# Adaptive-norm recurrent and Fourier mixing block with 32-expert top-4 MoE

A Trainium2 kernel in Tile, and a series of changes to it. Each change is traced through the code, then its result is given.

The kernel normalises 256 tokens with modulation from `ada` matmuls, runs recurrent, Fourier and merge steps from a scheduled list `seq`, and then a mixture of 32 experts with four chosen per token. Weights stream through the 19-slot pool `rng` by DMA, scratch comes from tags of the pool `tmp`, such as the eight-slot `t2k`, and matmuls write eight PSUM banks. In the expert loop `up` computes the gated activations, `turn` transposes them, and `down` projects them; four `acc` banks collect the combined rows through `add_rows`. Tokens beyond an expert's first slots are handled under `tc.If`, and what remains goes through `block_x` inside `last_slots`. Accesses to tiles are tracked, so reads and writes of one tile keep code order, and a slot passes to a later tile after the earlier one's last access.

## The inputs

The reference program's inputs, by name, type and shape:

~~~text
x: float32 [1, 256, 1024]
c: float32 [1, 1024]
ctx: float32 [1, 256, 1024]
c_ctx: float32 [1024]
w_ada: float32 [1, 1024, 6144]
b_ada: float32 [1, 6144]
norm1: float32 [1, 1024]
w_in: float32 [1, 1024, 4608]
conv_w: float32 [1, 4, 1024]
conv_b: float32 [1, 1024]
gate_a_w: float32 [1, 2, 8, 128, 128]
gate_a_b: float32 [1, 2, 1024]
gate_x_w: float32 [1, 2, 8, 128, 128]
gate_x_b: float32 [1, 2, 1024]
lru_lambda: float32 [1, 2, 1024]
w_fourier: float32 [1, 512, 1024]
w_rnn: float32 [1, 1024, 1024]
w_out: float32 [1, 1024, 1024]
norm2: float32 [1, 1024]
w_router: float32 [1, 1024, 32]
b_router: float32 [1, 32]
w_gu: float32 [1, 32, 1024, 2048]
b_gu: float32 [1, 32, 2048]
w_down: float32 [1, 32, 1024, 1024]
b_down: float32 [1, 32, 1024]
norm_f: float32 [1024]
~~~

## The kernel

This version passes the check below. Parts that the changes do not touch are left out, as marked.

~~~python
import math
from contextlib import ExitStack
import numpy as np
import concourse.bass as bass
import concourse.tile as tile
from concourse import mybir
from concourse._compat import with_exitstack
import concourse._compat as _compat
def _quiet(msg, *args, **kwargs):
    pass
_compat.warn_once_per_call_stack = _quiet
_compat.log.warn_once_per_call_stack = _quiet
F32 = mybir.dt.float32
F32R = mybir.dt.float32r
BF = mybir.dt.bfloat16
I32 = mybir.dt.int32
U32 = mybir.dt.uint32
AF = mybir.ActivationFunctionType
OP = mybir.AluOpType
AX = mybir.AxisListType
ET = mybir.EngineType
P = 128
T = 256
D = 1024
KD = D // P
DF = 512
NE = 32
TOPK = 4
FE = 1024
CAP = 64
SUB = 32
BOTH = 3 * SUB
EPS = 1e-6
ALPHA = 1.702
LIMIT = 7.0
SLOT = 2048
NSLOT = 19
NT2K = 8
CW = 256
LAST = NE
FIRST = 2
BIG = 3e38
LA = 4
WIDTH = 10
LAG = 0.0
ROOM = 3.59
SLACK = 1.55
SPARE = 0
ORDER = "a g0 a R1 a g1 four0 a a M0 four1 R2 g2 G3 G2 g3 a M4 G1 a R3 a g4 M1 g5 G0 M6 a M5 a f0 M2 a g6 g7 M7 M3 a f1 f2 r0 a f3 r1 a a r2 r3 o0 o1 a o2 o3"
KEEP = "179751691773701935118751"
BIAS = 8
HEAD = "ada0 R0 ada1 ada2 ada3 F0 ada4 F1 ada5 ada6 ada7"
STEPS = "p0 s0 l0 R0 p1 n0 s1 l1 p2 s2 l2 F0 p3 mR01 s3 mR02 l3 p4 mF02 F1 s4 mR03 mF03 l4 p5 mR04 s5 p6 mF14 l5 s6 p7 mF05 l6 mF15 s7 mR06 mF06 l7 mF07 mF17 mR07"
SPLIT = {"R0": "APVP", "F0": "VPVP", "F1": "APVP"}
WARM = 10
HEAD_END = 62.0
STEP = {"R": 5.85, "F": 2.95, "g": 2.85, "G": 2.95, "M": 2.95, "f": 2.95, "r": 2.95, "o": 2.95, "four": 2.0, "ada": 1.05}
def order_of(text):
    n = 0
    for w in text.split():
        if w == "a":
            yield "ada", n
            n += 1
        else:
            yield w.rstrip("0123456789"), int(w[-1])
S_C, S_CC, S_N1, S_N2, S_CW, S_CB, S_GA, S_GX, S_LAM, S_END = 0, 8, 16, 24, 32, 64, 72, 88, 104, 120
C_ID, C_UT, C_IO, C_END = 0, 128, 256, 512
B_CH, B_END = 512, 768
N_C = T // 2 + 1
@with_exitstack
def block_kernel(ctx: ExitStack, tc: tile.TileContext, x, cx, small, b_ada, w_ada0, w_ada, w_in, gate_w,
                 w_f, w_r, w_o, w_rt, b_rt, w_gu, b_gu, w_dn, b_dn, nf, c_a, c_b, out):
    nc = tc.nc
    V, S, G, PE = nc.vector, nc.scalar, nc.gpsimd, nc.tensor
    per = ctx.enter_context(tc.tile_pool(name="per", bufs=1))
    tmp = ctx.enter_context(tc.tile_pool(name="tmp", bufs=1))
    rng = ctx.enter_context(tc.tile_pool(name="rng", bufs=NSLOT))
    psp = ctx.enter_context(tc.tile_pool(name="psp", bufs=8, space=bass.MemoryType.PSUM))
    ctx.enter_context(tc.manual_schedule())
    def bank():
        return psp.tile([P, 512], F32, name="bank")
    def t2k(dt=F32):
        return tmp.tile([P, 512], dt, name="t2k", bufs=NT2K)
    def extra(name, shape=(P, 8 * 67)):
        return tmp.tile(list(shape), F32, name=name)
    def square_sum(src, acc):
        junk = tmp.tile([P, src.shape[-1]], BF, name="t2k", bufs=NT2K)
        S.activation(junk, src, AF.Square, accum_out=acc)
# ... lines 89 to 91 left out
    def book(e, cost, after=0.0):
        tf[e] = max(tf[e], now[0], after) + cost
        return tf[e]
    def least(after=0.0, **cost):
        return min(cost, key=lambda e: max(tf[e], now[0], after) + cost[e])
# ... lines 97 to 99 left out
    def slot(name, dt=F32):
        assert free[0] > 0, name
        free[0] -= 1
        t = rng.tile([P, SLOT], dt, name="slot")
        held[name] = t
        return t
    def drop(*names):
        for name in names:
            del held[name]
            free[0] += 1
    def load(name, src, a):
        t = slot(name)
        if a == 0:
            nc.sync.dma_start(out=t[:src.shape[0], :src.shape[1]], in_=src)
        else:
            nc.sync.dma_start(out=t.rearrange("p (a f) -> p a f", a=a) if a > 1 else t, in_=src)
        at[name] = book("D", 2.6, now[0] + 1.5) + 2.0
    def pump(keep=0):
        while todo and free[0] > keep:
            load(*todo.pop(0))
    def get(name, a):
        while name not in held:
            load(*todo.pop(0))
        return held[name].rearrange("p (a f) -> p a f", a=a)
    w_of = {"R": (w_in, 2), "F": (w_in, 0), "G": (w_in, 6), "M": (w_in, 10), "r": (w_r, 0), "o": (w_o, 0)}
    seq = []
    for n, c in order_of(ORDER):
        seq.extend([((n, c), j) for j in range(1 if n in ("g", "four", "ada") else 2)])
    for w in HEAD.split():
        n, c = w.rstrip("0123456789"), int(w[-1])
        if n == "ada":
            todo.append((w, w_ada0[c], 1))
        else:
            todo.append((w, w_of[n][0][w_of[n][1] + c], 1))
    for it, j in seq:
# ... lines 135 to 140 left out
        elif it[0] == "g" and c % 4 == 0:
            todo.append((f"gates{c // 4}", gate_w[c // 4], 1))
        elif it[0] == "ada":
            todo.append((f"ada{8 + c}", w_ada[c // 8, c % 8], 1))
    for e in range(NE + 1):
        if e < NE:
# ... lines 147 to 155 left out
    sm = t2k()[:S_END, :P]
    nc.sync.dma_start(out=sm, in_=small)
    ca = per.tile([P, C_END], F32, name="ca")
    nc.sync.dma_start(out=ca, in_=c_a)
    ident = ca[:, C_ID:C_ID + P]
    before = ca[:, C_UT:C_UT + P]
    iota1 = ca[:, C_IO:C_IO + T]
    xs = per.tile([P, 2, D], F32, name="xs")
    hc = slot("hc").rearrange("p (t d) -> p t d", t=2)
    hx = slot("hx").rearrange("p (t d) -> p t d", t=2)
    for a, src in ((xs, x), (hc, cx)):
        for t in range(2):
            nc.sync.dma_start(out=a[:, t], in_=src[t * P:(t + 1) * P])
    b0 = t2k()[:2 * KD, :P]
    nc.sync.dma_start(out=b0, in_=b_ada[0:4].rearrange("a (b f) -> (a b) f", f=P))
    tf["D"] = 8.0
    pump(10)
    def ada_bias(g):
        b4 = t2k()[:4]
        nc.sync.dma_start(out=b4, in_=b_ada[4 * g:4 * g + 4])
        return b4
    def hilo(hi, lo, src, n, after=0.0):
# ... lines 178 to 184 left out
        cv, cp = 0.08 + 0.00124 * n, 0.45 + 0.0023 * n
        if least(t, V=cv, P=cp + LAG) == "V":
            V.tensor_sub(lo, src, hi)
            return book("V", cv, t)
        G.tensor_sub(lo, src, hi)
        return book("P", cp, t)
    def mm3(p, l, r, start, stop):
        PE.matmul(p, lhsT=l[0], rhs=r[0], start=start, stop=False, skip_group_check=True)
        PE.matmul(p, lhsT=l[0], rhs=r[1], start=False, stop=False, skip_group_check=True)
        PE.matmul(p, lhsT=l[1], rhs=r[0], start=False, stop=stop, skip_group_check=True)
    pt = bank()
    PE.transpose(pt[:, :S_END], sm, ident[:S_END, :S_END])
    smT = per.tile([P, S_END], F32, name="smT")
    V.tensor_copy(smT, pt[:, :S_END])
    sg = tmp.tile([P, 16], F32, name="sg")
    S.activation(sg, smT[:, S_C:S_C + 16], AF.Sigmoid)
    sil = tmp.tile([P, KD, 32], F32, name="ct")
# ... lines 202 to 204 left out
    def rstd_of(ss, n):
        v = tmp.tile([P, 4, 4], F32, name="rs", bufs=3)[:, :, :n]
        V.tensor_scalar(v[:, 0], ss, 0.25 / D, 0.25 * EPS, op0=OP.mult, op1=OP.add)
        S.activation(v[:, 1], v[:, 0], AF.Sqrt)
        V.reciprocal(v[:, 2], v[:, 1])
        for t in range(n):
            V.scalar_tensor_tensor(v[:, 3, t:t + 1], v[:, 2, t:t + 1], v[:, 0, t:t + 1], v[:, 1, t:t + 1],
                                   op0=OP.mult, op1=OP.add)
        V.reciprocal(v[:, 3], v[:, 3])
        return v[:, 3]
    lam = smT[:, S_LAM:S_END]
    sp = per.tile([P, 2, 16], F32, name="sp")
    lw = tmp.tile([P, 4, 16], F32, name="lw")
    def decay():
        G.tensor_scalar(lw[:, 0], lam, -1.0, None, op0=OP.mult)
        V.tensor_tensor(lw[:, 1], lam, lw[:, 0], op=OP.min)
        S.activation(lw[:, 1], lw[:, 1], AF.Exp)
        G.tensor_scalar(lw[:, 2], lw[:, 1], 2.0, None, op0=OP.add)
        V.reciprocal(lw[:, 2], lw[:, 2])
        G.tensor_mul(lw[:, 1], lw[:, 1], lw[:, 2])
        G.tensor_mul(lw[:, 2], lw[:, 1], lw[:, 1])
        G.tensor_scalar(lw[:, 3], lw[:, 2], 1.0 / 19, 1.0 / 17, op0=OP.mult, op1=OP.add)
        for j in (15, 13, 11, 9, 7, 5, 3, 1):
            G.tensor_mul(lw[:, 3], lw[:, 3], lw[:, 2])
            G.tensor_scalar(lw[:, 3], lw[:, 3], 1.0 / j, None, op0=OP.add)
        G.tensor_mul(lw[:, 3], lw[:, 3], lw[:, 1])
        G.tensor_scalar(lw[:, 3], lw[:, 3], 16.0, None, op0=OP.mult)
        G.tensor_scalar(lw[:, 0], lw[:, 0], 0.0, 8.0, op0=OP.max, op1=OP.mult)
        G.tensor_add(sp[:, 1], lw[:, 3], lw[:, 0])
        G.tensor_scalar(sp[:, 0], sp[:, 1], 0.5, None, op0=OP.mult)
        G.tensor_scalar(sp[:, 1], sp[:, 1], -1.0, None, op0=OP.mult)
    decay()
    ss = tmp.tile([P, 4], F32, name="ss", bufs=2)
    S.activation(sg[:, 0:1], sg[:, 0:1], AF.Sqrt)
    for i, src in enumerate((xs[:, 0], xs[:, 1], hc[:, 0], hc[:, 1])):
        if i % 2:
            V.scalar_tensor_tensor(hx[:, 1], src, 1.0, src, op0=OP.mult, op1=OP.mult, accum_out=ss[:, i:i + 1])
# ... lines 242 to 244 left out
    def normed(o):
        for t in range(2):
            S.activation(hx[:, t, o], xs[:, t, o], AF.Copy, scale=rs[:, t:t + 1])
        for t in range(2):
            V.tensor_scalar(hc[:, t, o], hc[:, t, o], rs[:, 2 + t:3 + t], None, op0=OP.mult)
    normed(slice(0, 2 * P))
    def ada_step(p, n, k):
        w = get(f"ada{n}", 4)
        for j in range(4):
            PE.matmul(p[32 * j:32 * j + 32], lhsT=sil[:, k, :], rhs=w[:, j], start=k == 0, stop=False,
                      skip_group_check=True)
        drop(f"ada{n}")
    def ada_end(p, b4, m):
        for j in range(4):
            PE.matmul(p[32 * j:32 * j + 32], lhsT=ident[0:4, j:j + 1].to_broadcast([4, 32]), rhs=b4,
                      start=False, stop=True, skip_group_check=True)
        S.activation(m, p, AF.Copy)
        return m
    def ada_cols(m):
        p = bank()
        for c in range(4):
            PE.transpose(p[:, c * P:(c + 1) * P], m[:, c * P:(c + 1) * P], ident)
        return p.rearrange("p (c v j r) -> p c v j r", c=4, v=2, j=2)
    def ada_row(m, j, dst, scale=1.0):
        p = bank()
        PE.matmul(p, lhsT=ident[:, 32 * j:32 * j + 1].to_broadcast([P, P]), rhs=m, start=True, stop=True)
        S.activation(dst, p, AF.Copy, scale=scale)
    sp_of, bk_of = {}, {}
    def split_half(it, j):
# ... lines 274 to 279 left out
        else:
            raw, key, last = get(f"{n}{c}", KD)[:, 4 * j:4 * j + 4], f"{n}{c}", j
        t = slot(f"{n}{c}s{j}", F32R).rearrange("p (s k f) -> p s k f", s=2, k=4)
        at[it, j] = hilo(t[:, 0], t[:, 1], raw, D, at.get(key, 0.0))
        if n == "f":
# ... lines 285 to 288 left out
    def hparts(k, i, o=0, n=T):
        return [h[:, k, o:o + n] for h in hT[i]]
    def pe_R(c, ks):
        if ks[0] == 0:
            bk_of["R", c] = [bank(), bank()]
        for k in ks:
            t = sp_of[("R", c), k // 4]
            for i in range(2):
                for a in range(2):
                    mm3(bk_of["R", c][i][:, a * T:(a + 1) * T], [t[:, s, k % 4, i * P:(i + 1) * P] for s in range(2)],
                        hparts(k, a), k == 0 and a == 0, k == KD - 1)
    def pe_w(it, j, acts):
        if j == 0:
            bk_of[it] = bank()
        t = sp_of[it, j]
        for k in range(4 * j, 4 * j + 4):
            for i in range(2):
                mm3(bk_of[it][:, i * T:(i + 1) * T], [t[:, s, k % 4, i * P:(i + 1) * P] for s in range(2)], acts(k),
                    k == 0 and i == 0, k == KD - 1)
    def pe_t(it, ks, acts):
        if ks[0] == 0:
            bk_of[it] = bank()
        for k in ks:
            t = sp_of[it, k // 4]
            for i in range(2):
                mm3(bk_of[it][:, i * T:(i + 1) * T], acts(k, i), [t[:, s, k % 4] for s in range(2)],
                    k == 0 and i == 0, k == KD - 1)
    def pe_f(it, j):
        if j == 0:
            bk_of[it] = bank()
        t = sp_of[it, 0]
        for g in range(4):
            mm3(bk_of[it][:, j * T:(j + 1) * T], [t[:, s, g, j * P:(j + 1) * P] for s in range(2)],
                [yTs[:, s, g] for s in range(2)], g == 0 and j == 0, g == 3)
    def two(p):
        return p.rearrange("p (a t) -> p a t", a=2)
    Z, U, A, L, GP, PG = {}, {}, {}, {}, {}, {}
    yl = None
    def tap(j, h):
        return smT[:, S_CW + j * KD + h:S_CW + j * KD + h + 1]
    def conv_z(c):
        ub = per.tile([P, 2, 512], F32, name="row")
# ... lines 331 to 352 left out
    def gate_split(h):
        gw, us = [t2k(F32R), t2k(F32R)], [t2k(F32R), t2k(F32R)]
        key = f"gates{h // 4}"
        t = hilo(gw[0], gw[1], get(key, 4)[:, h % 4], 512, at[key])
        if h % 4 == 3:
            drop(key)
        at[("g", h), 0] = max(t, hilo(us[0], us[1], U[h], 512, at["u", h]))
        GP[h] = gw, us
    def pe_gates(h):
        gw, us = GP.pop(h)
        PG[h] = []
        for d in range(2):
            for i in range(2):
                p = bank()
                o = (2 * i + d) * P
                mm3(p, [g[:, o:o + P] for g in gw], us, True, True)
                PG[h].append(p)
# ... lines 370 to 381 left out
    def lru_decay(h):
        l = L[h]
        for d in range(2):
            c = d * KD + h
            S.activation(A[h][:, d], l[:, 0, d], AF.Exp, scale=sp[:, 1, c:c + 1])
            S.activation(l[:, 0, d], l[:, 0, d], AF.Tanh, scale=sp[:, 0, c:c + 1])
            at["d", h] = book("A", 1.45 if d or h % 2 else 2.7)
            V.scalar_tensor_tensor(l[:, 1, d], A[h][:, d], 1.0, l[:, 1, d], op0=OP.add, op1=OP.mult)
            at["b", h, d] = book("V", 1.06, at["d", h])
    def lru_sqrt(c):
        for h in (2 * c, 2 * c + 1):
            S.activation(L[h][:, 0], L[h][:, 0], AF.Sqrt)
            at["s", h] = book("A", 1.05 if h % 2 else 2.35)
# ... lines 395 to 453 left out
    def merge_slot(i):
        if i not in mg:
            mg[i] = slot(f"mg{i}").rearrange("p (k t) -> p k t", k=KD)
        return mg[i]
# ... lines 458 to 460 left out
    def add(level, needs, engines, f, *args):
        units.append((level, len(at) + len(units), needs, engines, f, args))
        units.sort(key=lambda u: u[0])
    def slots_of(f):
        return 2 if f is ys_part and not ysp else 1 if f is lru_out and yl is None else 0
    def run_unit(force=False):
        for u in units:
            if all(k in at and (force or at[k] <= now[0] + SLACK) for k in u[2]) \
                    and (force or min(tf[e] for e in u[3]) < now[0] + ROOM and free[0] >= slots_of(u[4])):
                units.remove(u)
                u[4](*u[5])
                return True
        return False
    ada_p, ada_b = {}, {}
    g1b = None
    mod2 = per.tile([P, 2, KD], F32, name="mod2")
    wrt = tmp.tile([P, KD, NE], F32, name="gw")
    ss2 = tmp.tile([P, 2, 4], F32, name="ss2")
    pl = []
    def tokens(k, t):
        return hparts(k, 1, t * P, P)
    def x_half(k):
        return hparts(k, 1)
    def pre(it, j):
        n, c = it
        if n == "g":
            gate_split(c)
        elif n in w_of or n == "f":
            split_half(it, j)
    def mid(it, j):
# ... lines 491 to 509 left out
        elif n == "ada":
# ... lines 511 to 515 left out
            if k == KD - 1:
                m = per.tile([P, 512], F32, name="m2") if g == 2 else t2k()
# ... lines 518 to 621 left out
    ones = per.tile([P, P], F32, name="ones")
    V.memset(ones, 1.0)
    lb = per.tile([P, NE], F32, name="lb")
    bt = per.tile([3 * NE, 2 * FE], BF, name="bt")
    sel = per.tile([3 * NE, NE], BF, name="sel")
    brt = per.tile([1, NE], F32, name="brt")
    iota0 = per.tile([P, NE], F32, name="iota0")
    V.tensor_scalar(iota0, iota1[:, :NE], -1.0, None, op0=OP.add)
    def bias_load():
        raw = slot("bias")
        at["bias"] = book("D", 2.5) + 2.0
        for g in range(3):
            nc.sync.dma_start(out=raw[g * NE:(g + 1) * NE], in_=b_gu)
        V.tensor_add(sel, ident[:3 * NE, :NE], ident[:3 * NE, NE:2 * NE])
        V.tensor_add(sel, sel, ident[:3 * NE, 2 * NE:3 * NE])
# ... lines 637 to 649 left out
    def router_tables():
        p = bank()
        for k in range(KD):
            PE.matmul(p[:, :NE], lhsT=mod2[:, 0, k:k + 1].to_broadcast([P, P]), rhs=wrt[:, k, :],
                      start=k == 0, stop=False)
        PE.matmul(p[:, :NE], lhsT=ones[0:1, :], rhs=brt, start=False, stop=True)
        V.tensor_copy(lb, p[:, :NE])
        V.tensor_mul(wrt, wrt, mod2[:, 1].unsqueeze(2).to_broadcast([P, KD, NE]))
    def residual(c, p):
        s = slice(c * CW, (c + 1) * CW)
        q = t2k()
        for t in range(2):
            V.tensor_mul(q[:, t * T:(t + 1) * T], p[:, t], g1b[c // 2][:, (c % 2) * CW:(c % 2 + 1) * CW])
            V.tensor_add(xs[:, t, s], xs[:, t, s], q[:, t * T:(t + 1) * T])
            square_sum(xs[:, t, s], ss2[:, t, c:c + 1])
# ... lines 665 to 686 left out
    def small_tiles():
        return 4 * len(GP) + len(az) + 2 * (g1b is not None) + any(g not in (0, 2) and not done_ada[g] for g in ada_p)
    def may_pre(it):
        return it[0] != "g" or at.get(("u", it[1]), 1e9) <= now[0] + 1.0 and small_tiles() + 4 < NT2K
    done_ada = {1: False, 2: False}
    banks = [0]
    def banks_of(s):
        (n, c), j = s
        return {"R": 2, "g": 4, "four": 2}.get(n, 1) * (j == 0) if n != "ada" else (c % 8 == 0) + 2 * (c % 8 == 7)
# ... lines 696 to 709 left out
    sel2 = tmp.tile([P, 2], F32, name="sel2")
    V.tensor_reduce(sel2, ident.rearrange("p (j r) -> p r j", j=4)[:, :2], op=OP.add, axis=AX.X)
    mod = per.tile([P, 2, 2, KD], F32, name="mod")
    def warm(n):
        p = bank()
        for _ in range(n):
            PE.matmul(p[:, :P], lhsT=ident, rhs=ident, start=True, stop=True)
    bc = tmp.tile([P, 2 * KD], F32, name="bc")
# ... lines 718 to 749 left out
    def low(c):
        v = hp.pop(c)
        for a in range(2):
            V.tensor_sub(hT[a][1][:, c], v[:, a * T:(a + 1) * T], hT[a][0][:, c])
    hp = {}
    hT = []
    for j in range(2):
        hT.append([slot(f"hT{j}{s}", F32R).rearrange("p (k t) -> p k t", k=KD) for s in "hl"])
    heads = [(w[0], int(w[-1])) for w in SPLIT]
    n_of = dict.fromkeys(heads, 0)
    def head_mm(it, c):
        ks = range(n_of[it], c + 1)
        n_of[it] = c + 1
        if it[0] == "R":
            pe_R(it[1], ks)
        else:
            pe_t(it, ks, tokens)
    n_heads = len(heads)
    for w in STEPS.split():
# ... lines 769 to 780 left out
        else:
            raw = get(w, KD)
            for j in range(2):
                t = sp_of[(n, c), j] = slot(f"{w}s{j}", F32R).rearrange("p (s k f) -> p s k f", s=2, k=4)
                a, b = SPLIT[w][2 * j:2 * j + 2]
                if a == "A":
# ... lines 787 to 794 left out
    drop("hc", "hx")
    now[0] = HEAD_END
    ft = slot("ft")
    nc.sync.dma_start(out=ft[:, :B_END], in_=c_b)
    zf = ft[:, B_END:B_END + D].rearrange("p (t f) -> p t f", t=2)
    for it in heads:
# ... lines 801 to 803 left out
    banks[0] = 0
    nc.sync.dma_start(out=wrt, in_=w_rt.rearrange("(k p) e -> p k e", p=P))
    nc.sync.dma_start(out=brt, in_=b_rt)
    left = list(seq)
    made = set()
    def prepare(n, force=False):
        for s in left[:n]:
            if s not in made and (force or may_pre(s[0]) and free[0] > SPARE):
                assert s[0][0] != "g" or small_tiles() + 4 < NT2K, s
                pre(*s)
                made.add(s)
    def ripe(s):
        return (s in made or s[0][0] in ("four", "ada")) and all(at.get(k, 1e9) <= now[0] + SLACK for k in needs(*s))
    while left:
        pump(int(KEEP[(len(seq) - len(left)) * len(KEEP) // len(seq)]))
        got = set()
        for s in left[:WIDTH]:
            if s[0] not in got and (s[0][0] not in got or s[0][0] not in ("g", "r", "o", "f", "four", "ada")) and ripe(s):
                break
            got.update((s[0], s[0][0]))
# ... lines 824 to 846 left out
        if pending:
            post(*pending.pop(0))
        now[0] += STEP[it[0]]
        pending.append((it, j))
        if it[0] == "o":
# ... lines 852 to 858 left out
    g2b = per.tile([P, D], F32, name="row")
# ... lines 860 to 866 left out
    lg = per.tile([P, 2, NE + TOPK], F32, name="lg")
    G.memset(lg[:, :, NE:], -BIG)
    v8 = per.tile([P, 2, 8], F32, name="v8")
    mr = per.tile([P, 2, NE + TOPK], F32, name="mr")
    msk = per.tile([P, 2, NE], F32, name="msk")
    wts = per.tile([P, 2, NE], F32, name="wts")
    pos = per.tile([P, 2, NE], F32, name="pos")
    ex = per.tile([P, 2, 4], F32, name="ex")
    sq = tmp.tile([P, 2], F32, name="sq")
# ... lines 876 to 885 left out
    for t in range(2):
        V.match_replace(out=mr[:, t], in_to_replace=v8[:, t], in_values=lg[:, t], imm_value=BIG)
    V.tensor_scalar(msk, mr[:, :, :NE], BIG, None, op0=OP.is_equal)
    PE.matmul(p[:, :NE], lhsT=before, rhs=msk[:, 0], start=True, stop=True)
    PE.matmul(p[:, NE:2 * NE], lhsT=before, rhs=msk[:, 1], start=True, stop=False)
# ... lines 891 to 894 left out
    cnt = per.tile([1, NE], I32, name="cnt")
    def col(a, t, e):
        return a[:, t, e:e + 1] if e != "x" else cols[:, (2 if a is wts else 0) + t:(2 if a is wts else 0) + t + 1]
    def pick(parts):
        gm = tmp.tile([P, 2, 3 * CAP], F32, name="gm")[:, :, :sum(n for _, _, n in parts)]
        o = 0
        for e, s0, n in parts:
            for t in range(2):
                V.tensor_scalar(gm[:, t, o:o + n], iota1[:, s0:s0 + n], col(pos, t, e), rs2[:, t:t + 1],
                                op0=OP.is_equal, op1=OP.mult)
            o += n
        return gm
    def gather(gm, tiles):
        n = gm.shape[-1]
        w = min(n, P)
        m = 4 if n <= P else 2
        per_tile = 512 // w
        xT = [tiles[k // per_tile][:, k % per_tile * w:(k % per_tile + 1) * w] for k in range(KD)]
        xM = [tiles[-1][:, k * CAP:(k + 1) * CAP] for k in range(KD)]
        ps = [bank() for _ in range(KD // m)]
        for k in range(KD):
            p = ps[k // m][:, k % m * n:(k % m + 1) * n]
            for t in range(2):
                PE.matmul(p, lhsT=xs[:, t, k * P:(k + 1) * P], rhs=gm[:, t], start=t == 0, stop=t == 1)
        for k in range(KD):
            p = ps[k // m][:, k % m * n:(k % m + 1) * n]
            for o, c in ((xT[k], slice(0, w)), (xM[k], slice(w, n)))[:1 if n <= P else 2]:
                if k % 2:
                    S.activation(o, p[:, c], AF.Identity, bias=mod2[:, 0, k:k + 1], scale=mod2[:, 1, k:k + 1])
                else:
                    V.tensor_scalar(o, p[:, c], mod2[:, 1, k:k + 1], mod2[:, 0, k:k + 1], op0=OP.mult, op1=OP.add)
        return xT, xM
    def one_of(e):
        return sel[:, e:e + 1] if e != "x" else selx
    def gate_up(e, ps, xT, ks):
        for k in ks:
            wt = held[f"gu{e}.{k}"]
            for i, p in enumerate(ps):
                for j in range(2):
                    PE.matmul(p[j * CAP:(j + 1) * CAP], lhsT=xT[k],
                              rhs=wt[:, i * FE + j * 512:i * FE + (j + 1) * 512], start=k == 0, stop=False,
                              skip_group_check=True)
    def gate_bias(e, ps):
        for i, p in enumerate(ps):
            for j in range(2):
                PE.matmul(p[j * CAP:(j + 1) * CAP], lhsT=one_of(e).to_broadcast([3 * NE, CAP]),
                          rhs=bt[:, i * FE + j * 512:i * FE + (j + 1) * 512], start=False, stop=True,
                          skip_group_check=True)
    def up32(e, xT):
# ... lines 944 to 949 left out
        for j in range(4):
            PE.matmul(p[j * SUB:(j + 1) * SUB], lhsT=one_of(e).to_broadcast([3 * NE, SUB]),
                      rhs=bt[:, j * 512:(j + 1) * 512], start=False, stop=True, skip_group_check=True)
        return [p[:CAP], p[CAP:]]
    def swiglu(ps, g, s, u):
        V.tensor_scalar(g, ps[0], LIMIT, None, op0=OP.min)
        S.activation(s, g, AF.Sigmoid, scale=ALPHA)
        V.tensor_scalar(u, ps[1], LIMIT, -LIMIT, op0=OP.min, op1=OP.max)
        V.scalar_tensor_tensor(g, u, 1.0, g, op0=OP.add, op1=OP.mult)
        V.tensor_mul(g, g, s)
        return g
    def act_t(g, aT, r=0):
        n = g.shape[0]
        p = bank()
        for c in range(4):
            PE.transpose(p[:, c * n:(c + 1) * n], g[:, c * P:(c + 1) * P], ident[r:r + n, r:r + n])
        V.tensor_copy(aT[:, :4 * n], p[:, :4 * n])
        return aT
    def down(e, aT, n):
        m = P // n
        w = D // m
        p = bank()
        for k in range(KD):
            wt = held[f"dn{e}.{k // 2}"]
            j, c = divmod(k, 4)
            o = (2 * c + j) * n
            for h in range(m):
                PE.matmul(p[h * n:(h + 1) * n, :w], lhsT=aT[:, o:o + n],
                          rhs=wt[:, (k % 2) * D + h * w:(k % 2) * D + (h + 1) * w],
                          start=k == 0, stop=k == KD - 1, skip_group_check=True)
        return p[:, :w]
    def spread(gw, e, s0, n):
        for t in range(2):
            V.tensor_scalar(gw[t], iota1[:, s0:s0 + n], col(pos, t, e), col(wts, t, e),
                            op0=OP.is_equal, op1=OP.mult)
    def comb(gw, ct):
        p = bank()
        for t in range(2):
            PE.transpose(p[:gw.shape[-1], t * P:(t + 1) * P], gw[:, t], ident)
        V.tensor_copy(ct, p[:gw.shape[-1], :T])
        return ct
    def rows_of(p, y, o):
        for j in range(4):
            V.tensor_mul(y[j // 2][o:o + SUB, j % 2 * 256:(j % 2 + 1) * 256], p[j * SUB:(j + 1) * SUB],
                         g2b[j * SUB:(j + 1) * SUB, j * 256:(j + 1) * 256])
    def block_x(s0, work):
        b = [extra(f"b{i}")[:, :512] for i in range(4)]
        x, _ = gather(pick([("x", s0, CAP)]), [b[0]])
        ps = [bank(), bank()]
        gate_up("x", ps, x, range(KD))
        gate_bias("x", ps)
        g = swiglu(ps, work[:, :512], b[2], b[3])
        gwx = tmp.tile([P, 2, P], F32, name="gwx")[:, :, :CAP]
        ct = tmp.tile([P, T], F32, name="ctx")[:CAP]
        spread([gwx[:, t] for t in range(2)], "x", s0, CAP)
        aT = act_t(g, b[0])
        comb(gwx, ct)
        p = down("x", aT, CAP)
        for j in range(2):
            V.tensor_mul(b[2 + j][:CAP], p[j * CAP:(j + 1) * CAP], g2b[j * CAP:(j + 1) * CAP, j * 512:(j + 1) * 512])
        for t in range(2):
            for h in range(2):
                PE.matmul(acc[t][h], lhsT=ct[:, t * P:(t + 1) * P], rhs=b[2 + h][:CAP], start=False, stop=False,
                          skip_group_check=True)
    gm = pick([(0, 0, CAP), (1, 0, CAP)])
    V.tensor_copy(cnt, pc[0:1, :NE])
    xT, xM = gather(gm, [t2k(), t2k()])
    for t in range(2):
        V.tensor_scalar(ex[:, t, 0:1], v8[:, t, 0:1], -1.0, None, op0=OP.mult)
        S.activation(wts[:, t], lg[:, t, :NE], AF.Exp, bias=ex[:, t, 0:1])
        V.scalar_tensor_tensor(wts[:, t], wts[:, t], 1.0, msk[:, t], op0=OP.mult, op1=OP.mult, accum_out=ex[:, t, 1:2])
        V.reciprocal(ex[:, t, 2:3], ex[:, t, 1:2])
        V.tensor_scalar(wts[:, t], wts[:, t], ex[:, t, 2:3], None, op0=OP.mult)
    acc = [[bank() for _ in range(2)] for _ in range(2)]
    def add_start(bd):
        wT = t2k()
        V.tensor_mul(bd, bd, g2b[:NE])
        p = bank()
        for t in range(2):
            PE.transpose(p[:NE, t * P:(t + 1) * P], wts[:, t], ident)
        V.tensor_copy(wT[:NE, :T], p[:NE, :T])
        for t in range(2):
            for j in range(2):
                s = slice(j * 512, (j + 1) * 512)
                PE.matmul(acc[t][j], lhsT=wT[:NE, t * P:(t + 1) * P], rhs=bd[:, s], start=False, stop=False,
                          skip_group_check=True)
                PE.matmul(acc[t][j], lhsT=ident, rhs=xs[:, t, s], start=False, stop=False, skip_group_check=True)
        drop("bd")
    _, counts = nc.values_load_multi_w_load_instructions(
        cnt, engines=[ET.PE, ET.Activation, ET.DVE],
        skip_runtime_bounds_check_because="a count of tokens, from 0 to 256 by construction")
    base = per.tile([P, NE], F32, name="base")
    posx = per.tile([P, 2, NE], F32, name="posx")
    more = per.tile([1, NE + 1], I32, name="more")
    lw2 = tmp.tile([NE, 4], F32, name="lw2")
    def leftover():
        p = bank()
        for t in range(2):
            PE.matmul(p[:NE, 0:1], lhsT=msk[:, t], rhs=ones[:, 0:1], start=t == 0, stop=t == 1)
        V.memset(base, float(BOTH))
        V.memset(base[:, :FIRST], float(CAP))
        PE.transpose(p[:NE, 1:2], base[0:1], ident[0:1, 0:1])
        V.tensor_copy(lw2[:, 3:4], p[:NE, 1:2])
        V.tensor_tensor(lw2[:, 0:1], p[:NE, 0:1], lw2[:, 3:4], op=OP.is_gt)
        for t in range(2):
            V.tensor_sub(posx[:, t], pos[:, t], base)
        p = bank()
        PE.matmul(p[:NE, 0:1], lhsT=before[:NE, :NE], rhs=lw2[:, 0:1], start=True, stop=True)
        PE.matmul(p[:NE, 1:2], lhsT=before[:NE, :NE], rhs=ones[:NE, 0:1], start=True, stop=True)
        V.tensor_copy(lw2[:, 1:3], p[:NE, 0:2])
        s2 = tmp.tile([NE, NE], F32, name="s2")
        V.tensor_scalar(s2, iota0[:NE], lw2[:, 1:2], lw2[:, 0:1], op0=OP.is_equal, op1=OP.mult)
        p = bank()
        PE.matmul(p[0:1, :NE], lhsT=lw2[:, 2:3], rhs=s2, start=True, stop=True)
        PE.matmul(p[0:1, NE:NE + 1], lhsT=lw2[:, 0:1], rhs=ones[:NE, 0:1], start=True, stop=True)
        V.tensor_copy(more, p[0:1, :NE + 1])
    cols = selx = nfb = n_more = None
    def last_slots():
        nonlocal cols, selx, nfb
        nfb = slot("nfb")[:, :D]
        nc.sync.dma_start(out=nfb, in_=bass.AP(tensor=nf.tensor, offset=nf.offset, ap=[[0, P], [1, D]]))
        with tc.If(n_more > 0):
            with tc.For_i(0, n_more) as i:
                e = nc.values_load(more[0:1, bass.ds(i, 1)], min_val=0, max_val=NE - 1,
                                   skip_runtime_bounds_check_because="the index of an expert by construction")
                for k in range(KD):
                    t = held[f"gux.{k}"] = rng.tile([P, SLOT], F32, name="slot")
                    nc.sync.dma_start(out=t, in_=w_gu[bass.ds(e * D + k * P, P), :])
                for k in range(KD // 2):
                    t = held[f"dnx.{k}"] = rng.tile([P, SLOT], F32, name="slot")
                    nc.sync.dma_start(out=t.rearrange("p (a f) -> p a f", a=2),
                                      in_=w_dn[bass.ds(e * FE + 2 * k * P, 2 * P), :].rearrange("(a p) f -> p a f", p=P))
                cols = tmp.tile([P, 4], F32, name="cols")
                for t in range(2):
                    V.tensor_copy(cols[:, t:t + 1], posx[:, t, bass.ds(e, 1)])
                    V.tensor_copy(cols[:, 2 + t:3 + t], wts[:, t, bass.ds(e, 1)])
                work = rng.tile([P, SLOT], F32, name="slot")
                selx = tmp.tile([3 * NE, 1], BF, name="selx")
                V.tensor_copy(selx, sel[:, bass.ds(e, 1)])
                for s0 in (0, CAP, 2 * CAP):
                    block_x(s0, work)
    def add_rows(ct, y, start=False, stop=False):
        for t in range(2):
            for j in range(2):
                PE.matmul(acc[t][j], lhsT=ct[:, t * P:(t + 1) * P], rhs=y[j], start=start, stop=stop,
                          skip_group_check=True)
    yx = [extra(n)[:, :512] for n in ("b2", "b3")]
    for y in yx:
        G.memset(y, 0.0)
    gwx = tmp.tile([P, 2, P], F32, name="gwx")
    G.memset(gwx, 0.0)
    def third_down(e, g):
        b = t2k()
        gw3, ct3 = b[:, :2 * CAP].rearrange("p (t c) -> p t c", t=2), b[:CAP, 256:]
        for t in range(2):
            V.tensor_scalar(gw3[:, t].rearrange("p (h c) -> p h c", h=2),
                            iota1[:, 2 * SUB:3 * SUB].unsqueeze(1).to_broadcast([P, 2, SUB]), col(pos, t, e),
                            col(wts, t, e), op0=OP.is_equal, op1=OP.mult)
        aT = act_t(g[CAP:], t2k(), CAP)
        comb(gw3, ct3)
        rs = [slice(j * SUB, (j + 1) * SUB) for j in range(2)]
        rows_of(down(e, aT, SUB), [g[r] for r in rs], 0)
        for t in range(2):
            for j in range(2):
                PE.matmul(acc[t][j], lhsT=ct3[rs[j], t * P:(t + 1) * P], rhs=g[rs[j]], start=False, stop=False,
                          skip_group_check=True)
    b1 = extra("b1")[:CAP, :512]
    G.memset(b1, 0.0)
    g_of, aT_of = {}, {}
    def loaded(name):
        pump()
        while name not in held:
            load(*todo.pop(0))
    def up(e):
        loaded(f"gu{e}.{KD - 1}")
        xs_of = [q[:, e % 2 * CAP:(e % 2 + 1) * CAP] for q in xT]
        g = g_of[e] = t2k()
        if e < FIRST:
            ps = [bank(), bank()]
            for k in range(KD):
# ... lines 1130 to 1134 left out
            return
        swiglu(up32(e, [q[:, :SUB] for q in xs_of]), g[:CAP], t2k()[:CAP], t2k()[:CAP])
        with tc.If(counts[e] > SUB):
            swiglu(up32(e, [q[:, SUB:] for q in xs_of]), b1, t2k()[:CAP], t2k()[:CAP])
        with tc.If(counts[e] > 2 * SUB):
            swiglu(up32(e, [q[:, e % 2 * SUB:(e % 2 + 1) * SUB] for q in xM]), g[CAP:], t2k()[CAP:], t2k()[CAP:])
        for k in range(KD):
            drop(f"gu{e}.{k}")
        pump()
    def turn(e):
        p = bank()
        aT = aT_of[e] = t2k()
        if e < FIRST:
            parts = [(g_of[e], P)]
        else:
            parts = [(g_of[e][:CAP], CAP), (b1, CAP)]
        for i, (g, n) in enumerate(parts):
            for c in range(4):
                o = i * 256 + c * n
                PE.transpose(p[:, o:o + n], g[:, c * P:(c + 1) * P], ident[:n, :n])
        S.activation(aT, p, AF.Copy)
    up(0)
    turn(0)
    for e in range(LAST):
        i, final = (e - FIRST) % 4, e >= LAST - 2
        more_x = e % 2 == 0 and e + 2 < LAST
        if more_x:
            gm = pick([(e + 2, 0, CAP), (e + 3, 0, CAP), (e + 2, CAP, SUB), (e + 3, CAP, SUB)])
        if e < FIRST:
            if e == 0:
                gw = tmp.tile([P, 2, P], F32, name="gw")
            spread([gw[:, t, e * CAP:(e + 1) * CAP] for t in range(2)], e, 0, CAP)
        else:
            if i == 0:
                gw = tmp.tile([P, 2, P], F32, name="gw")
                if e > FIRST:
                    gwx = tmp.tile([P, 2, P], F32, name="gwx")
            spread([gw[:, t, i * SUB:(i + 1) * SUB] for t in range(2)], e, 0, SUB)
            if final:
                spread([gw[:, t, (i + 2) * SUB:(i + 3) * SUB] for t in range(2)], e, SUB, SUB)
            else:
                spread([gwx[:, t, i * SUB:(i + 1) * SUB] for t in range(2)], e, SUB, SUB)
        if e + 1 < LAST:
            up(e + 1)
        if more_x:
            xT, xM = gather(gm, [t2k(), t2k(), t2k()])
        loaded(f"dn{e}.{KD // 2 - 1}")
        aT = aT_of.pop(e)
        if e == 3:
            leftover()
        if e == 5:
            add_start(held["bd"][:NE, :D])
        if e == 6:
            n_more = nc.values_load(more[0:1, NE:NE + 1], min_val=0, max_val=NE,
                                    skip_runtime_bounds_check_because="a count of experts by construction")
        if e < FIRST:
            if e == 0:
                yp = [per.tile([P, 512], F32, name="m2"), extra("b0")[:, :512]]
            else:
                ct = comb(gw, tmp.tile([P, T], F32, name="ct"))
            p = down(e, aT, CAP)
            for j in range(2):
                r = slice(j * CAP, (j + 1) * CAP)
                V.tensor_mul(yp[j][e * CAP:(e + 1) * CAP], p[r], g2b[r, j * 512:(j + 1) * 512])
        else:
            if i == 0:
                add_rows(ct, yp, start=e == FIRST)
                if e > FIRST:
                    add_rows(ctx4, yx)
                yp = yx if final else [per.tile([P, 512], F32, name="m2"), extra("b0")[:, :512]]
            if i == 3 or e == LAST - 1:
                ct = comb(gw, tmp.tile([P, T], F32, name="ct"))
                if i == 3:
                    ctx4 = comb(gwx, tmp.tile([P, T], F32, name="ctx"))
            rows_of(down(e, aT, SUB), yp, i * SUB)
            with tc.If(counts[e] > SUB):
                rows_of(down(e, aT[:, 256:], SUB), yx, (i + 2 if final else i) * SUB)
            with tc.If(counts[e] > 2 * SUB):
                third_down(e, g_of[e])
        del g_of[e]
        for k in range(KD // 2):
            drop(f"dn{e}.{k}")
        if e + 1 < LAST:
            turn(e + 1)
    add_rows(ct, yx, stop=True)
    last_slots()
    ss3 = tmp.tile([P, 4], F32, name="ss", bufs=2)
    S.activation(ss2[:, 0, 0:1], ss2[:, 0, 0:1], AF.Sqrt)
    parts = [(t, j, slice(j * 512, (j + 1) * 512)) for t in range(2) for j in range(2)]
    for t, j, s in parts:
        square_sum(acc[t][j], ss3[:, 2 * t + j:2 * t + j + 1])
        if (t, j) != (1, 1):
            V.tensor_mul(xs[:, t, s], acc[t][j], nfb[:, s])
    s2 = tmp.tile([P, 2], F32, name="sq")
    V.tensor_reduce(s2, ss3.rearrange("p (t j) -> p t j", t=2), op=OP.add, axis=AX.X)
    rs3 = rstd_of(s2, 2)
    for t, j, s in parts:
        r = rs3[:, t:t + 1]
        if (t, j) == (1, 1):
            V.scalar_tensor_tensor(xs[:, t, s], acc[t][j], r, nfb[:, s], op0=OP.mult, op1=OP.mult)
        elif j == 0:
            S.activation(xs[:, t, s], xs[:, t, s], AF.Copy, scale=r)
        else:
            V.tensor_scalar(xs[:, t, s], xs[:, t, s], r, None, op0=OP.mult)
        nc.sync.dma_start(out=out[t * P:(t + 1) * P, s], in_=xs[:, t, s])
def _constants():
    ca = np.zeros((P, C_END), np.float32)
    ca[:, C_ID:C_ID + P] = np.eye(P)
    ca[:, C_UT:C_UT + P] = np.triu(np.ones((P, P)), 1)
    ca[:, C_IO:C_IO + T] = np.arange(1, T + 1)[None, :]
    l, k = np.meshgrid(np.arange(T), np.arange(T), indexing="ij")
    th = 2 * np.pi * ((l * k) % T) / T
    dft = np.concatenate([np.cos(th)[:, :N_C], np.sin(th)[:, 1:T // 2]], 1).reshape(2, P, T).transpose(1, 0, 2)
    l, k = np.meshgrid(np.arange(P), np.arange(P), indexing="ij")
    th = 2 * np.pi * ((l * k) % P) / P
    s = 1.0 / math.sqrt(T * P)
    cb = np.concatenate([dft.reshape(P, 2 * T), s * np.cos(th), -s * np.sin(th)], 1).astype(np.float32)
    return ca, cb
def _tiles(w, c):
    k, n = w.shape[0] // P, w.shape[1] // c
    return w.reshape(k, P, n, c).transpose(2, 1, 0, 3).reshape(n, P, k * c)
def _layout(inputs):
    a = {k: np.asarray(v) for k, v in inputs.items()}
    rows = [a[n].reshape(-1, P) for n in ("c", "c_ctx", "norm1", "norm2", "conv_w", "conv_b", "gate_a_b",
                                         "gate_x_b", "lru_lambda")]
    ca, cb = _constants()
    gates = np.stack([a[n].reshape(2, 2, 4, P, P) for n in ("gate_a_w", "gate_x_w")])
    r = {
# ... lines 1263 to 1284 left out
def kernel(**inputs):
# ... lines 1286 to 1289 left out
    args = [nc.dram_tensor(k, v.shape, mybir.dt.from_np(v.dtype), kind="ExternalInput").ap()
            for k, v in arrays.items()]
    args.append(nc.dram_tensor("out_0", (T, D), F32, kind="ExternalOutput").ap())
# ... lines 1293 to 1297 left out
~~~

## The check

Each version is built for the chip and then run in the instruction-level simulator with its race detector on. The run must end, and the outputs must be finite and agree with the reference within bounds. A version can fail by a data race (a PSUM bank conflict among them), a semaphore race, a deadlock, NaN or inf, wrong values, a read of memory that it has not written, or a refusal by the build. The simulator fills memory that was never written with NaN and refuses most reads of bytes that still belong to an earlier tile. Tile gives a tile its slot at its first write; tiles of one tag take their slots in the order in which the code first writes them, while other ready work may be reordered; a deadlock over slots is found when the kernel is built.

## Change 1, to the kernel above

~~~diff
--- before.py
+++ after.py
@@ -1065,9 +1065,7 @@
         V.tensor_copy(more, p[0:1, :NE + 1])
     cols = selx = nfb = n_more = None
     def last_slots():
-        nonlocal cols, selx, nfb
-        nfb = slot("nfb")[:, :D]
-        nc.sync.dma_start(out=nfb, in_=bass.AP(tensor=nf.tensor, offset=nf.offset, ap=[[0, P], [1, D]]))
+        nonlocal cols, selx
         with tc.If(n_more > 0):
             with tc.For_i(0, n_more) as i:
                 e = nc.values_load(more[0:1, bass.ds(i, 1)], min_val=0, max_val=NE - 1,
@@ -1207,6 +1205,11 @@
                 if i == 3:
                     ctx4 = comb(gwx, tmp.tile([P, T], F32, name="ctx"))
             rows_of(down(e, aT, SUB), yp, i * SUB)
+            if e == LAST - 2:
+                turn(LAST - 1)
+            elif final:
+                nfb = slot("nfb")[:, :D]
+                nc.sync.dma_start(out=nfb, in_=bass.AP(tensor=nf.tensor, offset=nf.offset, ap=[[0, P], [1, D]]))
             with tc.If(counts[e] > SUB):
                 rows_of(down(e, aT[:, 256:], SUB), yx, (i + 2 if final else i) * SUB)
             with tc.If(counts[e] > 2 * SUB):
@@ -1214,28 +1217,26 @@
         del g_of[e]
         for k in range(KD // 2):
             drop(f"dn{e}.{k}")
-        if e + 1 < LAST:
+        if e < LAST - 2:
             turn(e + 1)
+    last_slots()
     add_rows(ct, yx, stop=True)
-    last_slots()
     ss3 = tmp.tile([P, 4], F32, name="ss", bufs=2)
     S.activation(ss2[:, 0, 0:1], ss2[:, 0, 0:1], AF.Sqrt)
     parts = [(t, j, slice(j * 512, (j + 1) * 512)) for t in range(2) for j in range(2)]
     for t, j, s in parts:
         square_sum(acc[t][j], ss3[:, 2 * t + j:2 * t + j + 1])
-        if (t, j) != (1, 1):
+        if t == 0:
             V.tensor_mul(xs[:, t, s], acc[t][j], nfb[:, s])
     s2 = tmp.tile([P, 2], F32, name="sq")
     V.tensor_reduce(s2, ss3.rearrange("p (t j) -> p t j", t=2), op=OP.add, axis=AX.X)
     rs3 = rstd_of(s2, 2)
     for t, j, s in parts:
         r = rs3[:, t:t + 1]
-        if (t, j) == (1, 1):
+        if t:
             V.scalar_tensor_tensor(xs[:, t, s], acc[t][j], r, nfb[:, s], op0=OP.mult, op1=OP.mult)
-        elif j == 0:
+        else:
             S.activation(xs[:, t, s], xs[:, t, s], AF.Copy, scale=r)
-        else:
-            V.tensor_scalar(xs[:, t, s], xs[:, t, s], r, None, op0=OP.mult)
         nc.sync.dma_start(out=out[t * P:(t + 1) * P, s], in_=xs[:, t, s])
 def _constants():
     ca = np.zeros((P, C_END), np.float32)
~~~

`turn(LAST - 1)` moves ahead of expert 30's conditional blocks and the `nfb` load ahead of expert 31's, `last_slots()` moves before the closing `add_rows(ct, yx, stop=True)`, and the output scaling is redistributed. Two things are to be checked: whether `turn(LAST - 1)` can take its `t2k` slot and read finished `g_of` and `b1` there, and whether `block_x` can obtain tags `b2` and `b3` while `yx` awaits its read.

At `e == LAST - 2`, which is 30, `up(31)` stands earlier in the code. It writes `g_of[31][:CAP]` and, under `counts[e] > SUB`, `b1`; the transposes of `turn(LAST - 1)` read both and so follow those writes. `more_x` is false at 30, so the three `xT` tiles end with `up(31)`. Live in `t2k` are `g_of[30]`, `g_of[31]` and the `aT` tiles of 30 and 31, plus two in `third_down`: 6 of 8. This place holds.

`yx` takes the only slots of `b2` and `b3` at `G.memset(y, 0.0)`, since `tmp` has `bufs=1`. Its last reader is `add_rows(ct, yx, stop=True)`, now behind `last_slots()`. Inside `tc.If(n_more > 0)`, `block_x` asks for a new `b2`, which `swiglu` writes as `s`, and then a new `b3` as `u`.

The conditional block waits for the `b2` slot, with 1 held and 0 free. That slot waits for `add_rows`. `add_rows` accumulates into `acc`, which `block_x` writes earlier in the code, so it waits for the block. The circle is closed; `b3` has the same fault, but `b2` is written first.

Verdict: it deadlocks.

Result: the version deadlocked.

~~~text
DeadlockException: Deadlock detected!
Tile b2_13511 (needed by I-13457, BassTileConditionalBlock from kernel.py::1069) is waiting for a slot of tag 'b2' (without tag= or offset=, a tile's tag is its name) of pool 'tmp' (bufs=1); all of that tag's slots are held by b2_3202.
If the tiles on a line above must be live at the same time, raise bufs= for their tag or give some of them another tag.
  line 1294, in kernel: with tile.TileContext(nc) as tc:
~~~

## Change 2, to the kernel above

~~~diff
--- before.py
+++ after.py
@@ -993,8 +993,8 @@
             V.tensor_mul(y[j // 2][o:o + SUB, j % 2 * 256:(j % 2 + 1) * 256], p[j * SUB:(j + 1) * SUB],
                          g2b[j * SUB:(j + 1) * SUB, j * 256:(j + 1) * 256])
     def block_x(s0, work):
-        b = [extra(f"b{i}")[:, :512] for i in range(4)]
-        x, _ = gather(pick([("x", s0, CAP)]), [b[0]])
+        b = [work[:, i * 512:(i + 1) * 512] for i in range(4)]
+        x, _ = gather(pick([("x", s0, CAP)]), [b[1]])
         ps = [bank(), bank()]
         gate_up("x", ps, x, range(KD))
         gate_bias("x", ps)
@@ -1065,9 +1065,7 @@
         V.tensor_copy(more, p[0:1, :NE + 1])
     cols = selx = nfb = n_more = None
     def last_slots():
-        nonlocal cols, selx, nfb
-        nfb = slot("nfb")[:, :D]
-        nc.sync.dma_start(out=nfb, in_=bass.AP(tensor=nf.tensor, offset=nf.offset, ap=[[0, P], [1, D]]))
+        nonlocal cols, selx
         with tc.If(n_more > 0):
             with tc.For_i(0, n_more) as i:
                 e = nc.values_load(more[0:1, bass.ds(i, 1)], min_val=0, max_val=NE - 1,
@@ -1207,6 +1205,11 @@
                 if i == 3:
                     ctx4 = comb(gwx, tmp.tile([P, T], F32, name="ctx"))
             rows_of(down(e, aT, SUB), yp, i * SUB)
+            if e + 1 < LAST:
+                turn(e + 1)
+            else:
+                nfb = slot("nfb")[:, :D]
+                nc.sync.dma_start(out=nfb, in_=bass.AP(tensor=nf.tensor, offset=nf.offset, ap=[[0, P], [1, D]]))
             with tc.If(counts[e] > SUB):
                 rows_of(down(e, aT[:, 256:], SUB), yx, (i + 2 if final else i) * SUB)
             with tc.If(counts[e] > 2 * SUB):
@@ -1214,28 +1217,26 @@
         del g_of[e]
         for k in range(KD // 2):
             drop(f"dn{e}.{k}")
-        if e + 1 < LAST:
+        if e < FIRST:
             turn(e + 1)
+    last_slots()
     add_rows(ct, yx, stop=True)
-    last_slots()
     ss3 = tmp.tile([P, 4], F32, name="ss", bufs=2)
     S.activation(ss2[:, 0, 0:1], ss2[:, 0, 0:1], AF.Sqrt)
     parts = [(t, j, slice(j * 512, (j + 1) * 512)) for t in range(2) for j in range(2)]
     for t, j, s in parts:
         square_sum(acc[t][j], ss3[:, 2 * t + j:2 * t + j + 1])
-        if (t, j) != (1, 1):
+        if t == 0:
             V.tensor_mul(xs[:, t, s], acc[t][j], nfb[:, s])
     s2 = tmp.tile([P, 2], F32, name="sq")
     V.tensor_reduce(s2, ss3.rearrange("p (t j) -> p t j", t=2), op=OP.add, axis=AX.X)
     rs3 = rstd_of(s2, 2)
     for t, j, s in parts:
         r = rs3[:, t:t + 1]
-        if (t, j) == (1, 1):
+        if t:
             V.scalar_tensor_tensor(xs[:, t, s], acc[t][j], r, nfb[:, s], op0=OP.mult, op1=OP.mult)
-        elif j == 0:
+        else:
             S.activation(xs[:, t, s], xs[:, t, s], AF.Copy, scale=r)
-        else:
-            V.tensor_scalar(xs[:, t, s], xs[:, t, s], r, None, op0=OP.mult)
         nc.sync.dma_start(out=out[t * P:(t + 1) * P, s], in_=xs[:, t, s])
 def _constants():
     ca = np.zeros((P, C_END), np.float32)
~~~

`block_x` takes its scratch from quarters of `work`, `turn(e + 1)` and the `nfb` load precede the conditional blocks, `last_slots()` precedes the final `add_rows`, and output scaling changes. Two things are to be checked: whether each quarter of `work`, notably `b[0]` holding `g` and `aT`, is overwritten only after its last read, and whether `NT2K` slots cover `third_down` with the next `aT` live.

`gather` fills `b[1]`, columns 512 to 1023 of `work`, and `gate_up` reads it. `swiglu` puts `g` in columns 0 to 511, `s` in `b[2]` and `u` in `b[3]`. `act_t(g, b[0])` sends four 128-column transposes of `g` to a bank, and `V.tensor_copy` reads that bank before writing `b[0]`; those transposes are the only readers of the finished `g`. The later writes to `b[2 + j][:CAP]` follow the last uses of `s` and `u`. Every quarter is overwritten after its last read.

At `third_down(e, g_of[e])` the first conditional block has made the last read of the current `aT`. Live in `t2k` are three `xT` tiles, `g_of[e]`, `g_of[e + 1]` and the next `aT`, which is 6; `b` and the inner `aT` make 8 of `NT2K = 8`.

`yx` still holds `b2` and `b3` when `last_slots()` comes, but `block_x` asks for neither tag. The live `ct` has tag `ct`, while `block_x` uses `ctx`, whose last reader was `add_rows(ctx4, yx)` at 30. Each output is still `acc` times `nfb` times `r`.

Verdict: it passes the check.

Result: the version passed the check.

## Change 3, on top of change 2

~~~diff
--- before.py
+++ after.py
@@ -1002,7 +1002,7 @@
         gwx = tmp.tile([P, 2, P], F32, name="gwx")[:, :, :CAP]
         ct = tmp.tile([P, T], F32, name="ctx")[:CAP]
         spread([gwx[:, t] for t in range(2)], "x", s0, CAP)
-        aT = act_t(g, b[0])
+        aT = act_t(g, b[1])
         comb(gwx, ct)
         p = down("x", aT, CAP)
         for j in range(2):
@@ -1065,7 +1065,9 @@
         V.tensor_copy(more, p[0:1, :NE + 1])
     cols = selx = nfb = n_more = None
     def last_slots():
-        nonlocal cols, selx
+        nonlocal cols, selx, nfb
+        nfb = slot("nfb")[:, :D]
+        nc.sync.dma_start(out=nfb, in_=bass.AP(tensor=nf.tensor, offset=nf.offset, ap=[[0, P], [1, D]]))
         with tc.If(n_more > 0):
             with tc.For_i(0, n_more) as i:
                 e = nc.values_load(more[0:1, bass.ds(i, 1)], min_val=0, max_val=NE - 1,
@@ -1205,9 +1207,9 @@
                 if i == 3:
                     ctx4 = comb(gwx, tmp.tile([P, T], F32, name="ctx"))
             rows_of(down(e, aT, SUB), yp, i * SUB)
-            if e + 1 < LAST:
-                turn(e + 1)
-            else:
+            if e == LAST - 2:
+                turn(LAST - 1)
+            elif final:
                 nfb = slot("nfb")[:, :D]
                 nc.sync.dma_start(out=nfb, in_=bass.AP(tensor=nf.tensor, offset=nf.offset, ap=[[0, P], [1, D]]))
             with tc.If(counts[e] > SUB):
@@ -1217,7 +1219,7 @@
         del g_of[e]
         for k in range(KD // 2):
             drop(f"dn{e}.{k}")
-        if e < FIRST:
+        if e < LAST - 2:
             turn(e + 1)
     last_slots()
     add_rows(ct, yx, stop=True)
~~~

`block_x` writes `aT` into `b[1]`, `last_slots` loads `nfb` again besides the load in the last expert's turn, and of the early `turn` calls only `turn(LAST - 1)` stays ahead of the conditional blocks. Two things are to be checked: whether `x` in `b[1]` is fully read before `act_t` overwrites it, and whether both `nfb` tiles get slots and the final products read a loaded one.

`x` lies in `b[1]`, and its readers are the matmuls of `gate_up` for all eight `k`, which fill `ps`. `swiglu` reads `ps` to make `g` in columns 0 to 511, and `act_t` transposes `g` into a bank that `V.tensor_copy` reads before it writes `aT` to `b[1]`. The copy therefore follows every read of `x`. `down` reads `aT` there, and the next trip's `gather` writes `b[1]` after that read.

At `e` 31 the first `nfb` takes a slot. The eight `gu31` and four `dn30` tiles have been dropped by then, 12 slots, against four `dn31` loads. Four drops of `dn31` follow before `last_slots` calls `slot("nfb")` again, so `free[0]` is positive both times. The block then takes 8 `gux`, 4 `dnx` and `work`, 13 tiles; both `nfb` tiles make 15 of `NSLOT = 19`. `nonlocal` rebinds `nfb`, so the products read the second tile, behind its DMA.

`turn(e + 1)` runs once for each expert: at the end of the iteration for `e` up to 29, and early at 30.

Verdict: it passes the check.

Result: the version passed the check.

## Change 4, on top of change 2

~~~diff
--- before.py
+++ after.py
@@ -993,8 +993,8 @@
             V.tensor_mul(y[j // 2][o:o + SUB, j % 2 * 256:(j % 2 + 1) * 256], p[j * SUB:(j + 1) * SUB],
                          g2b[j * SUB:(j + 1) * SUB, j * 256:(j + 1) * 256])
     def block_x(s0, work):
-        b = [work[:, i * 512:(i + 1) * 512] for i in range(4)]
-        x, _ = gather(pick([("x", s0, CAP)]), [b[1]])
+        b = [extra(f"b{i}")[:, :512] for i in range(4)]
+        x, _ = gather(pick([("x", s0, CAP)]), [b[0]])
         ps = [bank(), bank()]
         gate_up("x", ps, x, range(KD))
         gate_bias("x", ps)
@@ -1217,7 +1217,7 @@
         del g_of[e]
         for k in range(KD // 2):
             drop(f"dn{e}.{k}")
-        if e < FIRST:
+        if e < LAST - 2:
             turn(e + 1)
     last_slots()
     add_rows(ct, yx, stop=True)
~~~

`block_x` goes back to the `extra` tiles `b0` to `b3` for scratch, and the trailing `turn(e + 1)` runs for every `e` below `LAST - 2`, besides the earlier call. Two things are to be checked: whether the repeated `turn` leaves `aT_of[e + 1]` correct within the `t2k` slots, and whether `b2` and `b3` are free for `block_x` while `add_rows(ct, yx, stop=True)` follows `last_slots()`.

For `e` from 2 to 29 `turn(e + 1)` is called twice, and both calls read `g_of[e + 1][:CAP]` and `b1`. Between them `third_down` writes rows of `g_of[e]` but none of `g_of[e + 1]`, and in the loop `b1` changes only in `up`, so both `aT` tiles get equal values. The first has no reader and gives its slot back after `S.activation(aT, p, AF.Copy)`. At `third_down` three `xT`, two `g_of`, one `aT` and two inner tiles make at most 8 of 8 `t2k` slots. This place holds.

`extra` takes tags from `tmp`, where `bufs=1`. `yx` has held the one `b2` and the one `b3` since `G.memset(y, 0.0)`, and is read last by `add_rows(ct, yx, stop=True)`, behind `last_slots()`. `block_x` again wants fresh tiles of both tags; its `b0` is free, because `add_rows(ct, yp, start=e == FIRST)` at 30 read the old one.

`swiglu` writes `s`, the new `b2`, before `u`, the new `b3`. So the `tc.If(n_more > 0)` block waits for `b2`; `b2` waits for `add_rows`; and `add_rows` must add into `acc` after the block's own matmuls into `acc`. No member can go first.

Verdict: it deadlocks.

Result: the version deadlocked.

~~~text
DeadlockException: Deadlock detected!
Tile b2_13819 (needed by I-13765, BassTileConditionalBlock from kernel.py::1069) is waiting for a slot of tag 'b2' (without tag= or offset=, a tile's tag is its name) of pool 'tmp' (bufs=1); all of that tag's slots are held by b2_3202.
If the tiles on a line above must be live at the same time, raise bufs= for their tag or give some of them another tag.
  line 1294, in kernel: with tile.TileContext(nc) as tc:
~~~
